# A change to a kernel

A Trainium2 kernel in raw Bass. Each change is traced through the code before it is run; then its result is given, and at the end why.

## The inputs

From the reference program:

~~~python
D_MODEL = 1024
BATCH = 1
SEQ = 256
DEPTH = 2
CTX_LEN = 256
GRID_W = 64
HEAD_DIM = 64
N_HEADS = 8
N_KV_HEADS = 2
GQA = N_HEADS // N_KV_HEADS
ATTN_WIDTH = N_HEADS * HEAD_DIM
KV_WIDTH = N_KV_HEADS * HEAD_DIM
WINDOW = 128
ATTN_BLOCK = 128
ATTN_SCALE = HEAD_DIM ** -0.5
ROPE_BASE = 10000.0
CONV_WIDTH = D_MODEL // 4
GM_WIDTH = D_MODEL // 4
GM_GROUPS = 4
GM_HEAD = GM_WIDTH // GM_GROUPS
CHUNK = 128
MIX_WIDTH = ATTN_WIDTH + CONV_WIDTH + GM_WIDTH
IN_WIDTH = ATTN_WIDTH + 2 * KV_WIDTH + 3 * CONV_WIDTH + 2 * GM_WIDTH
SPLIT_POINTS = (ATTN_WIDTH,
                ATTN_WIDTH + KV_WIDTH,
                ATTN_WIDTH + 2 * KV_WIDTH,
                ATTN_WIDTH + 2 * KV_WIDTH + CONV_WIDTH,
                ATTN_WIDTH + 2 * KV_WIDTH + 2 * CONV_WIDTH,
                ATTN_WIDTH + 2 * KV_WIDTH + 3 * CONV_WIDTH,
                ATTN_WIDTH + 2 * KV_WIDTH + 3 * CONV_WIDTH + GM_WIDTH)
N_GROUPS = 4
EXP_PER_GROUP = 8
TOP_K = 2
MOE_BLOCK = 128
def setup_inputs(seed=0):
    out = dict(first_inputs(seed))
    for name, value in second_inputs(seed + 1).items():
        if name != "x":
            out[name + "_2"] = value
    return out
def setup_inputs(seed=0):
    import zlib
    import numpy as np
    out = dict(_drawn_inputs(seed))
    spreads = {}
    factors = {'attn_sink': 8.0,
     'gm_bs': 5.396,
     'b_rg': 6.98,
     'b_re': 3.906,
     'swa_sinks_2': 8.0,
     'ssm_norm_w_2': 3.565,
     'norm_xq_w_2': 8.0,
     'norm_mem_w_2': 8.0}
    for name, (base, spread) in spreads.items():
        noise = np.random.default_rng([zlib.crc32(name.encode()), seed]).standard_normal(out[name].shape)
        drawn = base * np.exp(spread * noise) if base else spread * noise
        out[name] = __import__('jax').numpy.asarray(drawn.astype(out[name].dtype))
    for name, factor in factors.items():
        out[name] = (out[name] * factor).astype(out[name].dtype)
    return out
~~~

## The kernel

This version passes the check below. Parts that the changes do not touch are left out, as marked.

~~~python
from collections import defaultdict
from contextlib import ExitStack
import numpy as np
import concourse.bass as bass
from concourse import mybir
F32 = mybir.dt.float32
I32 = mybir.dt.int32
ALU = mybir.AluOpType
ACT = mybir.ActivationFunctionType
AX = mybir.AxisListType.X
P = 128
D = 1024
DC = D // P
DEPTH = 2
NX = 2
NH, HD, NKV = 8, 64, 2
GQA = NH // NKV
E = 32
NG, EPG = 4, 8
ALPHA = (2 * DEPTH) ** 0.25
EPS = 1e-6
QSCALE = HD ** -0.5
MEM_QSCALE = 256 ** -0.5
RING = 4
TILE = DC * 512
UNROLL = 4
OVERFLOW = tuple((2 * n - 1) // (P + 1) for n in (4 * P, 2 * P))
SLOT_BLOCKS = (8, 4)
XS_W = SLOT_BLOCKS[0] * P + P
ADA_TILES, IN_TILES, OUT_TILES, KV_TILES = 12, 4, 2, 4
IN2_TILES, OUT2_TILES, MEM_TILES = 12, 4, 5
STREAM = ("x0", "qb", "kb", "vb", "x1", "x2", "z0", "z1", "ga", "gb")
TURNED = ("x0", "x1", "x2", "qb", "kb")
_C = {}
_o = 0
for _n, _w in (("ident", 128), ("ustrict", 128), ("z0", 128), ("uincl", 128), ("ones", 128),
               ("z1", 128), ("causal", 128), ("none", 128), ("ge", 128), ("z2", 128),
               ("gt", 128), ("causal2", 128), ("iota", 128), ("tokid", 4), ("ropeA", 256),
               ("ropeB", 256)):
    _C[_n] = _o
    _o += _w
CONST_W = _o
def constants():
# ... lines 44 to 47 left out
    def put(name, v):
        v = np.asarray(v, np.float32)
        c[:, _C[name]:_C[name] + v.shape[1]] = v
    put("ident", i == j)
    put("ustrict", i < j)
    put("uincl", i <= j)
# ... lines 54 to 61 left out
    for t in range(NX):
# ... lines 63 to 65 left out
        col = (pos % 64).astype(np.float32)[:, None] * fr
        cos = np.concatenate([np.cos(row)] * 2 + [np.cos(col)] * 2, 1)
        sin = np.concatenate([-np.sin(row), np.sin(row), -np.sin(col), np.sin(col)], 1)
        o = _C["ropeA"] + t * 128
        c[:, o:o + 64], c[:, o + 64:o + 128] = cos, sin
        inv = np.float32(1.0) / (np.float32(10000.0) ** (np.arange(0, 64, 2, dtype=np.float32) / np.float32(64)))
        ang = pos.astype(np.float32)[:, None] * inv
        o = _C["ropeB"] + t * 128
        c[:, o:o + 64] = np.concatenate([np.cos(ang)] * 2, 1)
        c[:, o + 64:o + 128] = np.concatenate([-np.sin(ang), np.sin(ang)], 1)
    return c
def build(nc, d):
    with ExitStack() as ctx:
        program(nc, d, ctx)
def program(nc, d, ctx):
    def sb(name, shape, dt=F32):
        return ctx.enter_context(nc.sbuf_tensor(name, shape, dt))
    def sem(name):
        return ctx.enter_context(nc.semaphore(name))
    cst = sb("cst", [P, CONST_W])
    ring = sb("ring", [P, RING, DC, 512])
    S = sb("S", [P, 4, D])
    hb = sb("hb", [P, 4, D])
    hT = sb("hT", [P, 4 * D])
    modB = sb("modB", [P, 4, D])
# ... lines 91 to 100 left out
    SCR = 14900
    scr = sb("scr", [P, SCR])
    ps = ctx.enter_context(nc.psum_tensor("ps", [P, 8, 512], F32))
    def const(name, w=P, off=0):
        return cst[:, _C[name] + off:_C[name] + off + w]
    ident = const("ident")
    iota = const("iota")
    class Carve:
        def __init__(self, start=0):
            self.at = start
        def __call__(self, *shape):
            n = int(np.prod(shape))
            v = scr[:, self.at:self.at + n]
            self.at += n
            assert self.at <= SCR, self.at
            if len(shape) == 2:
                v = v.rearrange("p (a b) -> p a b", a=shape[0])
            if len(shape) == 3:
                v = v.rearrange("p (a b c) -> p a b c", a=shape[0], b=shape[1])
            return v
# ... lines 121 to 166 left out
    R = [cv(4, 128), cv(4, 128)]
    ov3 = cv(8, 32)
    ov4 = cv(8, 32)
    assert cv.at <= 4096, cv.at
    cv = Carve(4096)
    memT = cv(DC, 256)
# ... lines 173 to 182 left out
    kbT = cv(4, 256)
    xsn = scr[:, cv.at - 2048:cv.at].rearrange("p (a b) -> p a b", a=2)
    xp = cv(12, 259)
    xc = cv(12, 256)
# ... lines 187 to 192 left out
    W = sbuf_s
    W2 = sbuf_p
    cbm = sbuf_pT.rearrange("p a b c -> p (a b c)")[:, 0:512].rearrange("p (t g l) -> p t g l", t=2, g=2)
    stT = qaT.rearrange("p a b -> p (a b)").rearrange("p (g x) -> p g x", g=2)
    zB = modB[:, 0:2, :]
    gaB = modB[:, 2, :].rearrange("p (t x) -> p t x", t=2)
    gbB = modB[:, 3, :].rearrange("p (t x) -> p t x", t=2)
    mixB = hb[:, :, :].rearrange("p a b -> p (a b)").rearrange("p (t x) -> p t x", t=2)
    hB = S[:, 2:4, :]
    ydec = hB[:, 0, 0:512]
    class Cols:
        def __init__(self):
            self.at = 0
        def __call__(self, n):
            v = small[:, self.at:self.at + n]
            self.at += n
            assert self.at <= 1024
            return v
    col = Cols()
# ... lines 212 to 231 left out
    eacs = col(16)
    dst = col(16)
    cwB = col(48).rearrange("p (c k) -> p c k", c=12)
    cbB = col(12)
    ce = col(16).rearrange("p (c x) -> p c x", c=8)
    ov1 = col(8)
    nmem = col(16).rearrange("p (l c) -> p l c", l=2)
    mod_d = nc.dram_tensor("mod_scratch", (DEPTH, 2, 6 * D), F32, kind="Internal").ap()
    memT_d = nc.dram_tensor("memT_scratch", (DEPTH, P, 2048), F32, kind="Internal").ap()
    kv_d = nc.dram_tensor("kv_scratch", (DEPTH, P, TILE), F32, kind="Internal").ap()
    tok_d = nc.dram_tensor("tok_scratch", (512, D), F32, kind="Internal").ap()
    ys_d = nc.dram_tensor("ys_scratch", ((E + OVERFLOW[0]) * P, D), F32, kind="Internal").ap()
    ring_full = [sem(f"ring_full{i}") for i in range(RING)]
    acc_full, acc_free = sem("acc_full"), sem("acc_free")
    av_full, av_free = sem("av_full"), sem("av_free")
    mem_rows, mem_norm, mem_out, mem_in = sem("mem_rows"), sem("mem_norm"), sem("mem_out"), sem("mem_in")
    kv_out = sem("kv_out")
    norm_in, norm_used = sem("norm_in"), sem("norm_used")
    tp_full, tp_free = sem("tp_full"), sem("tp_free")
# ... lines 251 to 255 left out
    rows_out = sem("rows_out")
    mod_in = sem("mod_in")
# ... lines 258 to 289 left out
    def acc(n):
        return ps[:, n % 3, :]
    av_bank_ = ps[:, 3, :]
    def tpb(n):
        return ps[:, 4 + n % 2, :]
    def scb(n):
        return ps[:, 6 + n % 2, :]
    SEG_A = ADA_TILES + IN_TILES + OUT_TILES + KV_TILES
    SEG_B = IN2_TILES + OUT2_TILES + MEM_TILES
    baseA, baseM, baseB = [], [], []
# ... lines 300 to 316 left out
    def par_a(l, k):
        return 16 * (10 * l + k)
    def par_b(l):
        return 16 * (20 + 8 * (l + 1))
    def norm_b(l, k):
        return 16 * (2 * l + k + 1)
    def memory_tile(g):
        flat = ring[:, g % RING, :, :].rearrange("p c n -> p (c n)")
        return (flat[:, 0:2048].rearrange("p (c t) -> p c t", c=8),
                flat[:, 2048:4096].rearrange("p (t n) -> p t n", t=2))
    block = ctx.enter_context(nc.Block())
    @block.tensor
    def _(pe):
        T = defaultdict(int)
        mm = nc.tensor.matmul
        def acc_bank():
            if T["acc"] >= 3:
                pe.wait_ge(acc_free, T["acc"] - 2)
            T["acc"] += 1
            return acc(T["acc"] - 1)
        def av_bank():
            if T["av"] >= 1:
                pe.wait_ge(av_free, T["av"])
            T["av"] += 1
            return av_bank_
        def tp_bank():
            if T["tp"] >= 2:
                pe.wait_ge(tp_free, T["tp"] - 1)
            T["tp"] += 1
            return tpb(T["tp"] - 1)
        def sc_bank():
            if T["sc"] >= 2:
                pe.wait_ge(sc_free, T["sc"] - 1)
            T["sc"] += 1
            return scb(T["sc"] - 1)
        def tile(g):
            pe.wait_ge(ring_full[g % RING], 16 * (g // RING + 1))
            return ring[:, g % RING, :, :]
        def release(g):
            released[g] = (acc_full, T["acc"])
        def need(name, s, n=1):
            T[name] += n
            pe.wait_ge(s, T[name])
        def turn(chunks):
            bank = tp_bank()
            for i, c in enumerate(chunks):
                last = nc.tensor.transpose(bank[:, i * P:(i + 1) * P], c, ident)
            last.then_inc(tp_full, 1)
        def turn_rows(t, src, n):
            for c in range(0, n, 4):
                turn([src[:, (c + i) * P:(c + i + 1) * P] for i in range(min(4, n - c))])
        def rows_times(lhs, w, cols, n=DC):
            bank = acc_bank()
            for c in range(n):
                last = mm(bank[:, 0:cols], lhs(c), w(c), start=(c == 0), stop=(c == n - 1))
            last.then_inc(acc_full, 1)
        def attention(units, score, values, nkc, hw, fill=None, fills=0):
# ... lines 374 to 377 left out
            for i, (n, h) in enumerate(units):
# ... lines 379 to 382 left out
                if i < fills:
                    fill()
                pe.wait_ge(tp_free, T["tp"])
                if h % per == 0:
                    bank = av_bank()
# ... lines 388 to 393 left out
        def gqa_score(qT, kT, lo, hi):
            def score(n, h):
                bank = sc_bank()
                o = HD * (h % 2)
                mm(bank[:, 0:hi(n) - lo(n)], qT[o:o + HD, h // 2, n * P:(n + 1) * P],
                   kT[o:o + HD, h // GQA, lo(n):hi(n)], start=True, stop=True).then_inc(sc_full, 1)
            return score
        pe.wait_ge(const_in, 16 * 3)
        for l in range(DEPTH):
            g = baseA[l]
            nt = 4 if l < DEPTH - 1 else NX
            if l == 0:
                pe.wait_ge(c_ready, 1)
            for j in range(ADA_TILES):
                w = tile(g)
                bank = acc_bank()
                for c in range(DC):
                    for q in range(4):
                        last = mm(bank[32 * q:32 * q + 32, 0:P], cact32[:, c, :], w[:, c, q * P:(q + 1) * P],
                                  start=(c == 0), stop=(c == DC - 1))
                last.then_inc(acc_full, 1)
                release(g)
                g += 1
                if l == 0 and j == 5:
                    pe.wait_ge(mem_norm, 1)
                    for t in range(NX):
                        turn_rows(t, hb[:, t, :], DC)
            for t in range(4):
                need("h", h_ready)
                turn_rows(t, hb[:, t, :], DC)
            pe.wait_ge(tp_free, T["tp"])
            w = tile(g)
            for t in range(nt):
                rows_times(lambda c: hT8[:, c, t * P:(t + 1) * P], lambda c: w[:, c, :], 512)
            release(g)
# ... lines 429 to 448 left out
            for t in range(4):
# ... lines 450 to 452 left out
                turn([hb[:, t, 512 + i * P:512 + (i + 1) * P] for i in range(2)])
            pe.wait_ge(tp_free, T["tp"])
            need("v", v_ready)
            for t in range(nt):
# ... lines 457 to 468 left out
            for t in range(nt):
                need("h", h_ready)
                turn([hb[:, t, i * P:(i + 1) * P] for i in range(4)])
                turn([hb[:, t, (6 + i) * P:(7 + i) * P] for i in range(2)])
            pe.wait_ge(tp_free, T["tp"])
            need("v", v_ready)
            for j in range(OUT_TILES):
# ... lines 476 to 482 left out
            def memory_keys(k):
                w = tile(g + k // 2)
                bank = sc_bank()
                for q in range(2):
                    m = 2 * (k % 2) + q
                    for c in range(DC):
                        last = mm(bank[:, q * 256:(q + 1) * 256], w[:, c, m * P:(m + 1) * P], memT[:, c, :],
                                  start=(c == 0), stop=(c == DC - 1))
                last.then_inc(sc_full, 1)
                released[g + k // 2] = (sc_full, T["sc"])
            def memory_values(k):
                w = tile(g + 2 + k // 2)
                bank = sc_bank()
                t = k % 2
                for c in range(DC):
                    last = mm(bank, memT[:, c, t * P:(t + 1) * P], w[:, c, :], start=(c == 0), stop=(c == DC - 1))
                last.then_inc(sc_full, 1)
                released[g + 2 + k // 2] = (sc_full, T["sc"])
            for k in range(4):
                memory_keys(k)
            for t in range(nt):
                need("h", h_ready)
                turn_rows(t, hb[:, t, :], DC)
            pe.wait_ge(tp_free, T["tp"])
            pe.wait_ge(par_in, par_a(l, 10))
            for t in range(nt):
# ... lines 509 to 531 left out
            pe.wait_ge(av_free, T["av"])
            pe.wait_ge(tp_free, T["tp"])
            pe.wait_ge(sc_free, T["sc"])
            K0 = slot_blocks_before[l]
# ... lines 536 to 564 left out
            with pe.Fori(0, E // UNROLL) as i:
                for u in range(UNROLL):
                    p = u % 2
                    def moe_tile(k):
                        q = G0 + 3 * u + k
                        pe.wait_ge(ring_full[q % RING], i * 48 + 16 * (q // RING + 1))
                        return ring[:, q % RING, :, :]
                    b = i * UNROLL + (B0 + u)
                    pe.wait_ge(m_xc, i * UNROLL + (B0 + l + u + 1))
                    w = (moe_tile(0), moe_tile(1))
                    is_wide = pe.value_load(wide[0:1, bass.ds(i * UNROLL + u, 1)], min_val=0, max_val=1)
                    def up(flag):
                        for k, (bank, done) in enumerate(((p, m_h1), (2 + p, m_h3))):
                            products(bank, lambda c: w[k][:, c, :], DC, 512, lambda c: xgT[:, p, c, :],
                                     flag).then_inc(done, 1)
# ... lines 580 to 631 left out
        for l in range(DEPTH):
            g = baseB[l]
            for t in range(NX):
                need("h", h_ready)
                for c in (0, 4):
                    turn([hB[:, t, (c + i) * P:(c + i + 1) * P] for i in range(4)])
            pe.wait_ge(tp_free, T["tp"])
            def rows(g, t, cols, half=None):
                w = tile(g)
                if half in (None, 0):
                    T["open"] = acc_bank()
                for c in range(DC) if half is None else range(4 * half, 4 * half + 4):
                    last = mm(T["open"][:, 0:cols], hT16[:, c, t * P:(t + 1) * P], w[:, c, 0:cols],
                              start=(c == 0), stop=(c == DC - 1))
                if half in (None, 1):
                    last.then_inc(acc_full, 1)
                    release(g)
            def cols_T(g, part, half=None):
                w = tile(g)
                if half in (None, 0):
                    T["open"] = acc_bank()
                for q in range(2) if half is None else (half,):
                    m = 2 * part + q
                    for c in range(DC):
                        last = mm(T["open"][:, q * 256:(q + 1) * 256], w[:, c, m * P:(m + 1) * P], hT16[:, c, :],
                                  start=(c == 0), stop=(c == DC - 1))
                if half in (None, 1):
                    last.then_inc(acc_full, 1)
                    release(g)
            stream_at = g + 2
            def stream(k, half=None):
                (cols_T if STREAM[k // 2] in TURNED else lambda g, t, half: rows(g, t, 512, half))(
                    stream_at + k // 2, k % 2, half)
            def fill():
                stream(T["half"] // 2, T["half"] % 2)
                T["half"] += 1
# ... lines 668 to 673 left out
            for t in range(NX):
                need("qk", qk_ready)
                turn([mixB[:, t, i * P:(i + 1) * P] for i in range(4)])
                turn([mixB[:, t, 512 + i * P:512 + (i + 1) * P] for i in range(2)])
            pe.wait_ge(tp_free, T["tp"])
            attention([(n, h) for n in range(NX) for h in range(NH)],
                      gqa_score(qaT, kaT, lambda n: 0, lambda n: 256),
# ... lines 681 to 690 left out
            def fox_score(n, h):
                bank = sc_bank()
                o = HD * (h % 2)
                mm(bank[:, 0:256], qbT[o:o + HD, h // 2, n * P:(n + 1) * P], kbT[o:o + HD, h // 2, :],
                   start=True, stop=False)
                mm(bank[:, 0:256], spf[:, 0, h:h + 1].to_broadcast([P, P]), const("uincl", 256),
                   start=False, stop=False)
                mm(bank[:, 0:256], spf[:, 1, h:h + 1].to_broadcast([P, P]), const("z0", 256),
                   start=False, stop=True).then_inc(sc_full, 1)
# ... lines 700 to 715 left out
            need("v", v_ready)
            pe.wait_ge(tp_free, T["tp"])
            for q in range(2):
                bank = acc_bank()
                mm(bank, bmn[:, q * P:(q + 1) * P], xds[:, q * 512:(q + 1) * 512],
                   start=True, stop=True).then_inc(acc_full, 1)
            def decay(i):
                t, q4 = i // 4, i % 4
                bank = sc_bank()
                for q in range(4):
                    h = 4 * q4 + q
                    last = mm(bank[:, q * P:(q + 1) * P], dta[:, t, h:h + 1].to_broadcast([P, P]),
                              const("uincl"), start=True, stop=True)
                last.then_inc(sc_full, 1)
# ... lines 730 to 753 left out
            def mixed(n, t, k, bank):
                w = tile(g + 2 * k + n)
                for c in range(DC):
                    last = mm(bank, hT16[:, 8 * k + c, t * P:(t + 1) * P], w[:, c, :],
                              start=(k == 0 and c == 0), stop=(k == 1 and c == DC - 1))
                return last
            for t in range(NX):
                need("h", h_ready)
                for c in (0, 4):
                    turn([mixB[:, t, (c + i) * P:(c + i + 1) * P] for i in range(4)])
            pe.wait_ge(tp_free, T["tp"])
            banks = {}
            for n, t in ((0, 0), (0, 1), (1, 0)):
                banks[n, t] = acc_bank()
                mixed(n, t, 0, banks[n, t])
            for t in range(NX):
                need("h", h_ready)
                for c in (8, 12):
                    turn([mixB[:, t, (c + i) * P:(c + i + 1) * P] for i in range(4)])
            pe.wait_ge(tp_free, T["tp"])
            for n, t in ((0, 0), (0, 1), (1, 0)):
                mixed(n, t, 1, banks[n, t]).then_inc(acc_full, 1)
# ... lines 776 to 781 left out
            for t in range(NX):
                need("h", h_ready)
                for c in (0, 4):
                    turn([hB[:, t, (c + i) * P:(c + i + 1) * P] for i in range(4)])
            pe.wait_ge(tp_free, T["tp"])
            for j in range(2):
                for part in range(2):
                    cols_T(g + j, part)
            kmT, vm = memory_tile(g + 2)
            def mem_score(n, h):
                bank = sc_bank()
                for k in range(2):
                    last = mm(bank[:, 0:256], qmT[:, 2 * h + k, n * P:(n + 1) * P], kmT[:, 2 * h + k, :],
                              start=(k == 0), stop=(k == 1))
                last.then_inc(sc_full, 1)
# ... lines 797 to 801 left out
            for t in range(NX):
                need("h", h_ready)
                for c in (0, 4):
                    turn([mixB[:, t, (c + i) * P:(c + i + 1) * P] for i in range(4)])
            pe.wait_ge(tp_free, T["tp"])
            for j in range(2):
                for t in range(NX):
                    rows(g + 3 + j, t, 512)
    @block.sync
    def _(sp_):
        sp_.dma_start(cst[:, :], d["consts"]).then_inc(const_in, 16)
        sp_.dma_start(S[:, 0:2, :], d["x"].rearrange("(t p) n -> p t n", p=P)).then_inc(const_in, 16)
        sp_.dma_start(S[:, 2:4, :], d["ctx"].rearrange("(t p) n -> p t n", p=P)).then_inc(const_in, 16)
        def slot(g):
            if g >= RING:
                s, v = released[g - RING]
                sp_.wait_ge(s, v)
            return ring[:, g % RING, :, :].rearrange("p c n -> p (c n)")
        def dense(src, n, g):
            for i in range(n):
                dst = slot(g + i)
                sp_.dma_start(dst, src[i]).then_inc(ring_full[(g + i) % RING], 16)
        for l in range(DEPTH):
            dense(d["denseA"][l], SEG_A, baseA[l])
            G0, B0 = baseM[l], blocks_before[l]
            dense(d["moe"][l], 3 * UNROLL, G0)
            with sp_.Fori(0, E // UNROLL - 1) as i:
                for j in range(3 * UNROLL):
                    q = j - RING
                    s = (m_h1, m_h3, m_y)[q % 3]
                    sp_.wait_ge(s, i * UNROLL + (B0 + UNROLL + q // 3 + 1))
                    sp_.dma_start(ring[:, (G0 + j) % RING, :, :].rearrange("p c n -> p (c n)"),
                                  d["moe"][l][i * (3 * UNROLL) + (3 * UNROLL + j)]).then_inc(ring_full[(G0 + j) % RING], 16)
            o = ov[l]
            sp_.wait_ge(idx_ready, l + 1)
            n_over = sp_.value_load(ovid[0:1, 8:9], min_val=0, max_val=8)
            with sp_.If(n_over > 0):
                sp_.wait_ge(m_y, B0 + E)
                for j in range(OVERFLOW[l]):
                    if j > 0:
                        sp_.wait_ge(o["y"], j)
                    e = sp_.value_load(ovid[0:1, j:j + 1], min_val=0, max_val=E - 1)
                    for k, n in enumerate(("w1_in", "w3_in", "w2_in")):
                        sp_.dma_start(ring[:, (G0 + 3 * E + k) % RING, :, :].rearrange("p c n -> p (c n)"),
                                      d["moe"][l][e * 3 + k]).then_inc(o[n], 16)
                sp_.wait_ge(o["y"], OVERFLOW[l])
        for l in range(DEPTH):
            kv_at = IN2_TILES + OUT2_TILES + 2
            dense(d["denseB"][l], kv_at, baseB[l])
            at = baseB[l] + kv_at
            dst = slot(at)
            sp_.wait_ge(kv_out, 16 * (l + 1))
            sp_.dma_start(dst, kv_d[l]).then_inc(ring_full[at % RING], 16)
            dense(d["denseB"][l][kv_at:], SEG_B - kv_at - 1, at + 1)
        sp_.wait_ge(out_ready, 1)
        sp_.dma_start(d["out"].rearrange("(t p) n -> p t n", p=P), hb[:, 0:2, :]).then_inc(out_done, 16)
        sp_.wait_ge(out_done, 16)
    @block.gpsimd
    def _(pool):
        T = defaultdict(int)
        def load(dst, src, s):
            pool.dma_start(dst, src).then_inc(s, 16)
        def used(n=1):
            T["used"] += n
            pool.wait_ge(mod_used, T["used"])
        for p in range(2):
            load(idcol[0:1, p:p + 1], d["consts"].bitcast(I32)[0:1, 0:1], m_yw[p])
        load(hb[:, 0:2, :], d["mem_2"].rearrange("(t p) n -> p t n", p=P), mem_rows)
        load(nmem.rearrange("p l c -> p (l c)"), d["norm_mem_cols"], mem_rows)
        for l in range(DEPTH):
            nt = 4 if l < DEPTH - 1 else NX
            if l > 0:
                pool.wait_ge(phase, 2 * (2 * l))
            bada = d["b_ada"][l:l + 1, :].rearrange("a (n j x) -> a j n x", n=ADA_TILES, j=4)
            for j in range(4):
                load(mst[32 * j:32 * j + 32, :, :], bada[:, j, :, :].to_broadcast([32, ADA_TILES, P]), bada_in)
            if l == 0:
                load(cact[:, :, :].rearrange("p a b -> p (a b)"), d["cpack"], bada_in)
# ... lines 880 to 884 left out
            for half in range(2):
                T["rr"] += 1
                pool.wait_ge(rows_ready, T["rr"])
                sl = slice(half * ADA_TILES // 2, (half + 1) * ADA_TILES // 2)
                for r in range(2):
                    load(mod_d[l, r].rearrange("(n j x) -> j n x", n=ADA_TILES, j=4)[:, sl, :],
                         mst[r:P:32, sl, :], rows_out)
                T["ro"] += 32
                pool.wait_ge(rows_out, T["ro"])
                if half == 0:
                    for r in range(2):
                        for k in range(2):
                            load(modB[:, 2 * r + k, :],
                                 mod_d[l, r:r + 1, k * D:(k + 1) * D].to_broadcast([P, D]), mod_in)
            load(gmw.rearrange("p a b -> p (a b)"), d["gm_ws"][l], par_in)
            used()
            for r in range(2 if nt == 4 else 1):
                load(modB[:, r, :], mod_d[l, r:r + 1, 2 * D:3 * D].to_broadcast([P, D]), mod_in)
            used()
            for r in range(2 if nt == 4 else 1):
                for k in range(2):
                    load(modB[:, 2 * r + k, :],
                         mod_d[l, r:r + 1, (3 + k) * D:(4 + k) * D].to_broadcast([P, D]), mod_in)
            load(lnB[:, 0, :], d["ln2_g"][l:l + 1, :].to_broadcast([P, D]), par_in)
# ... lines 909 to 920 left out
            for r in range(2 if nt == 4 else 1):
                load(modB[:, r, :], mod_d[l, r:r + 1, 5 * D:6 * D].to_broadcast([P, D]), mod_in)
            pool.wait_ge(tok_out, T["to"])
            pool.wait_ge(idx_ready, l + 1)
            B0, K0 = blocks_before[l], slot_blocks_before[l]
            for k in range(SLOT_BLOCKS[l]):
                if k >= 4:
                    pool.wait_ge(rows_T, 3 * (K0 + k - 3))
                pool.indirect_dma_start(hb[:, k % 4, :], None, tok_d,
                                        bass.IndirectOffsetOnAxis(ap=slot_tok[:, k:k + 1], axis=0)
                                        ).then_inc(rows_in[k % 4], 16)
            with pool.Fori(0, E // UNROLL) as i:
                for u in range(UNROLL):
                    pool.wait_ge(m_ye, i * UNROLL + (B0 + u + 1))
                    pool.dma_start(ys_d[bass.ds(i * (UNROLL * P) + u * P, P), :],
                                   ysb[:, u % 2, :]).then_inc(m_yw[u % 2], 16)
            for p in range(2):
# ... lines 938 to 956 left out
        def mixer_params(l):
            load(lnB[:, 1, :], d["ssm_norm_w_2"][l:l + 1, :].to_broadcast([P, D]), par_in)
            load(snk, d["swa_sinks_2"][l:l + 1, :].to_broadcast([P, NH]), par_in)
            load(bfd[:, 0:8], d["b_forget_2"][l:l + 1, :].to_broadcast([P, 8]), par_in)
            load(bfd[:, 8:24], d["dt_bias_2"][l:l + 1, :].to_broadcast([P, 16]), par_in)
            load(aneg, d["a_log_2"][l:l + 1, :].to_broadcast([P, 16]), par_in)
            load(dskip, d["d_skip_2"][l:l + 1, :].to_broadcast([P, 16]), par_in)
            load(cwB.rearrange("p a b -> p (a b)"), d["conv_w_2"][l], par_in)
            load(cbB, d["conv_b_2"][l], par_in)
# ... lines 966 to 979 left out
    def _(act):
        T = defaultdict(int)
        A = nc.scalar.activation
        def copy_turned(out, n, scale=None):
            T["tp"] += 1
            act.wait_ge(tp_full, T["tp"])
            src = tpb(T["tp"] - 1)[:, 0:n * P].rearrange("p (c x) -> p c x", c=n)
            A(out, src, ACT.Copy, scale=1.0 if scale is None else scale).then_inc(tp_free, 1)
        def for_dve(f):
            T["d2a"] += 1
            act.wait_ge(dve_to_act, T["d2a"])
            f().then_inc(act_to_dve, 1)
# ... lines 992 to 1004 left out
        def leave():
            for_dve(lambda: A(mx[:, 1:2], mx[:, 1:2], ACT.Copy))
            act.wait_ge(act_to_dve, T["d2a"])
            act.sem_inc(phase, 1)
        for l in range(DEPTH):
            nt = 4 if l < DEPTH - 1 else NX
            if l == 0:
# ... lines 1012 to 1015 left out
                A(ce, cact[:, :, :], ACT.Exp, scale=-1.0).then_inc(c_exp, 1)
                act.wait_ge(mem_rows, 32)
                for t in range(NX):
                    last = A(hb[:, 2 + t, :], hb[:, t, :], ACT.Square, accum_out=rstd[:, t:t + 1])
                last.then_inc(act_to_dve, 1)
                for_dve(lambda: A(rstd[:, 0:NX], rstd[:, 0:NX], ACT.Sqrt))
                T["d2a"] += 1
                act.wait_ge(dve_to_act, T["d2a"])
                for t in range(NX):
                    last = A(hb[:, t, :], hb[:, t, :], ACT.Copy, scale=rstd[:, t:t + 1])
                last.then_inc(mem_norm, 1)
                act.wait_ge(tp_free, 4)
                for k in range(DEPTH):
                    act.dma_start(memT_d[k], hT[:, 2048 * k:2048 * (k + 1)]).then_inc(mem_out, 16)
                T["tp"] += 4
                act.wait_ge(mem_out, 32)
            for t in range(4):
                for c in (0, 4):
                    copy_turned(hT8[:, c:c + 4, t * P:(t + 1) * P], 4)
            for t in range(4):
                if t < nt:
                    copy_turned(qTA[:, :, t * P:(t + 1) * P], 4, QSCALE)
                copy_turned(kTA[:, :, t * P:(t + 1) * P], 2)
            for_dve(lambda: A(guv[:, 0:nt, :], guv[:, 0:nt, :], ACT.Gelu_apprx_tanh))
# ... lines 1040 to 1048 left out
            def memory_out(k):
                act.wait_ge(sc_full, T["sc"] + 1)
                A(kv_new[:, k // 4, (k % 4) * 512:(k % 4 + 1) * 512] if k < 4 else
                  kv_new[:, 1, (k % 2) * D + (k - 4) // 2 * 512:(k % 2) * D + (k - 4) // 2 * 512 + 512],
                  scb(T["sc"]), ACT.Copy).then_inc(sc_free, 1)
                T["sc"] += 1
# ... lines 1055 to 1074 left out
            def expert_tokens(p, index, done):
                at = act.value_load(starts[0:1, index], min_val=0, max_val=SLOT_BLOCKS[l] * P)
                A(xgT[:, p, 0:3, :], xs_lo[:, :, bass.ds(at, P)], ACT.Copy)
                A(xgT[:, p, 3:8, :], xs_hi[:, :, bass.ds(at, P)], ACT.Copy).then_inc(done, 1)
            expert_tokens(0, slice(0, 1), m_xc)
            with act.Fori(0, E // UNROLL) as i:
# ... lines 1081 to 1102 left out
        def silu(buf):
            for_dve(lambda: A(buf, buf, ACT.Silu))
        def softplus_exps(i):
            if i == 1:
                for_dve(lambda: A(sp[1][:, :, :], sp[1][:, :, :], ACT.Exp, scale=-1.0))
                for_dve(lambda: A(aneg, aneg, ACT.Exp))
# ... lines 1109 to 1146 left out
    def _(dve):
        T = defaultdict(int)
        V = nc.vector
        def step(ins):
            T["dve"] += 1
            ins.then_inc(dve_step, 1)
            dve.wait_ge(dve_step, T["dve"])
        def go(ins):
            T["dve"] += 1
            ins.then_inc(dve_step, 1)
        def done():
            dve.wait_ge(dve_step, T["dve"])
        def tell(ins, s):
            T[s.name] += 1
            ins.then_inc(s, 1)
            dve.wait_ge(s, T[s.name])
        def tt(out, a, b, op):
            return V.tensor_tensor(out, a, b, op)
        def ts(out, a, s1, s2, op0, op1=None):
            if op1 is None:
                return V.tensor_scalar(out, a, s1, None, op0)
            return V.tensor_scalar(out, a, s1, s2, op0, op1)
        def stt(out, a, s, b, op0, op1):
            return V.scalar_tensor_tensor(out=out, in0=a, scalar=s, in1=b, op0=op0, op1=op1)
        def acc_job():
            T["acc"] += 1
            dve.wait_ge(acc_full, T["acc"])
            return acc(T["acc"] - 1)
        def read(ins):
            tell(ins, acc_free)
        def by_act(ins=None):
            if ins is None:
                ins = V.tensor_copy(mx[:, 1:2], mx[:, 0:1])
            ins.then_inc(dve_to_act, 1)
            T["a2d"] += 1
            dve.wait_ge(act_to_dve, T["a2d"])
# ... lines 1183 to 1198 left out
        def av_job():
            T["av"] += 1
            dve.wait_ge(av_full, T["av"])
            return av_bank_
        def attention(units, nk, masks, cq, sink, heads, hw, finish, extra=None):
            per = 512 // hw
            lag = min(2, per // 2)
            def close(i):
                n, hq = units[i][0], units[i][1] // per
                hs = slice(hq * per, (hq + 1) * per)
                dve.wait_ge(p_ready, T["p"] + i + 1)
                if sink:
                    step(tt(esk, snk, nm[:, n, hs], ALU.add))
                    by_act()
                    step(tt(rsum[:, n, hs], rsum[:, n, hs], esk, ALU.add))
                step(V.reciprocal(rinv[:, n, hs], rsum[:, n, hs]))
                bank = av_job().rearrange("p (h x) -> p h x", h=per)
                finish(n, hq, bank, rinv[:, n, hs].unsqueeze(2).to_broadcast([P, per, hw]))
# ... lines 1217 to 1245 left out
            T["p"] += len(units)
        def layer_norm(nt, src, width):
            for t in range(nt):
                for c in range(0, width, 512):
                    k = c // 512
                    step(V.bn_stats(bst[:, 6 * k:6 * k + 6], src(t)[:, c:min(width, c + 512)]))
                step(V.bn_aggr(mv[:, t, :], bst[:, 0:6 * ((width + 511) // 512)]))
            by_act(ts(rstd[:, 0:nt], mv[:, 0:nt, 1], EPS, None, ALU.add))
            step(V.reciprocal(rstd[:, 0:nt], rstd[:, 0:nt]))
        def norm_affine(nt):
            layer_norm(nt, lambda t: S[:, t, :], D)
            for t in range(nt):
                go(ts(S[:, t, :], S[:, t, :], mv[:, t, 0:1], rstd[:, t:t + 1], ALU.subtract, ALU.mult))
            done()
            for k, op in ((0, ALU.mult), (1, ALU.add)):
                for t in range(nt):
                    go(tt(S[:, t, :], S[:, t, :], lnB[:, k, :], op))
                done()
        def rms(src, scratch):
            for t in range(NX):
                step(tt(scratch(t), src(t), src(t), ALU.mult))
                step(V.tensor_reduce(rstd[:, t:t + 1], scratch(t), AX, ALU.add))
            by_act(ts(rstd[:, 0:NX], rstd[:, 0:NX], 1.0 / D, EPS, ALU.mult, ALU.add))
            step(V.reciprocal(rstd[:, 0:NX], rstd[:, 0:NX]))
        def leave():
            by_act()
            dve.sem_inc(phase, 1)
            T["phase"] += 2
            dve.wait_ge(phase, T["phase"])
        def modulate(nt, s):
            for t in range(nt):
                r = 2 * (t // 2)
                step(stt(hb[:, t, :], modB[:, r + 1, :], 1.0, S[:, t, :], ALU.add, ALU.mult))
                tell(tt(hb[:, t, :], hb[:, t, :], modB[:, r, :], ALU.add), s)
        step(V.memset(mx[:, :], 0.0))
        step(V.memset(small[:, 1023:1024], 0.0))
# ... lines 1282 to 1288 left out
        for l in range(DEPTH):
            nt = 4 if l < DEPTH - 1 else NX
            dve.wait_ge(bada_in, 16 * (5 + 4 * l))
            for j in range(ADA_TILES):
                bank = acc_job()
                read(tt(mst[:, j, :], bank[:, 0:P], mst[:, j, :], ALU.add))
                if j % 6 == 5:
                    tell(V.tensor_copy(mx[0:1, 1:2], mx[0:1, 0:1]), rows_ready)
                if l == 0 and j == 5:
                    T["a2d"] += 1
                    dve.wait_ge(act_to_dve, T["a2d"])
                    by_act(ts(rstd[:, 0:NX], rstd[:, 0:NX], 1.0 / D, EPS, ALU.mult, ALU.add))
                    V.reciprocal(rstd[:, 0:NX], rstd[:, 0:NX]).then_inc(dve_to_act, 1)
                    for i in range(4):
                        t, c = i // 2, 4 * (i % 2)
                        dve.wait_ge(tp_full, i + 1)
                        for k in range(DEPTH):
                            wide_mem = hT[:, 2048 * k:2048 * (k + 1)].rearrange("p (c t) -> p c t", c=DC)
                            ins = tt(wide_mem[:, c:c + 4, t * P:(t + 1) * P],
                                     tpb(i).rearrange("p (c x) -> p c x", c=4),
                                     nmem[:, k, c:c + 4].unsqueeze(2).to_broadcast([P, 4, P]), ALU.mult)
                            tell(ins, tp_free) if k == 1 else go(ins)
                    done()
            T["mod"] += 16 * 4
            dve.wait_ge(mod_in, T["mod"])
            modulate(4, h_ready)
            tell(V.tensor_copy(mx[0:1, 1:2], mx[0:1, 0:1]), mod_used)
            for t in range(nt):
                bank = acc_job()
# ... lines 1318 to 1364 left out
            def put_rows(n, hq, bank, inv):
                tell(tt(hb[:, n, 0:512].rearrange("p (h x) -> p h x", h=NH), bank, inv, ALU.mult), av_free)
                tell(V.tensor_copy(mx[:, 1:2], mx[:, 0:1]), h_ready)
# ... lines 1368 to 1405 left out
            def bc(v, n):
                return v[:, 0:nt].unsqueeze(2).to_broadcast([P, nt, n])
            def io(n, off=0):
                return iota[:, off:off + n].unsqueeze(1).to_broadcast([P, nt, n])
            def first_max(out, val, m, tmp, tmp1, n):
                step(V.tensor_reduce(m[:, 0:nt], val, AX, ALU.max))
                step(tt(tmp, val, bc(m, n), ALU.is_equal))
                step(ts(tmp, tmp, -64.0, None, ALU.mult))
                step(tt(tmp, tmp, io(n), ALU.add))
                step(V.tensor_reduce(tmp1[:, 0:nt], tmp, AX, ALU.min))
                step(tt(out, tmp, bc(tmp1, n), ALU.is_equal))
# ... lines 1417 to 1598 left out
            def conv(j, k):
                for c in range(4 * j, 4 * j + 4):
                    y = xc[:, c, :]
                    if k == 3:
                        go(ts(y, xp[:, c, 3:259], cwB[:, c, 3:4], cbB[:, c:c + 1], ALU.mult, ALU.add))
                    else:
                        go(stt(y, xp[:, c, k:k + 256], cwB[:, c, k:k + 1], y, ALU.mult, ALU.add))
                done()
# ... lines 1607 to 1633 left out
            def beside_a(i):
                softplus(i)
                if i >= 4 and i % 2 == 0:
                    take(i // 2 - 1)
                if i in (9, 11, 13, 15):
                    conv(0, (3, 0, 1, 2)[(i - 9) // 2])
            def beside_b(i):
                if i >= 4 and i % 2 == 0:
                    take(i // 2 + 7)
                if 5 <= i < 13:
                    conv(1 + (i - 5) // 4, (3, 0, 1, 2)[(i - 5) % 4])
# ... lines 1645 to 1655 left out
            def put_a(n, hq, bank, inv):
                out = mixB[:, n, 0:512].rearrange("p (h x) -> p h x", h=NH)
                tell(tt(out, bank, inv, ALU.mult), av_free)
# ... lines 1659 to 1665 left out
            def put_b(n, hq, bank, inv):
                out = mixB[:, n, 512:1024].rearrange("p (h x) -> p h x", h=NH)
                tell(tt(out, bank, inv, ALU.mult), av_free)
# ... lines 1669 to 1749 left out
            def put_m(n, hq, bank, inv):
                out = mixB[:, n, hq * 512:(hq + 1) * 512].rearrange("p (h x) -> p h x", h=2)
                tell(tt(out, bank, inv, ALU.mult), av_free)
                if hq == 1:
                    tell(V.tensor_copy(mx[:, 1:2], mx[:, 0:1]), h_ready)
# ... lines 1755 to 1765 left out
        tell(V.tensor_copy(mx[:, 1:2], mx[:, 0:1]), out_ready)
def _tile(w):
    out = np.zeros((P, DC, 512), w.dtype)
    out[:, :, :w.shape[1]] = w.reshape(DC, P, -1).transpose(1, 0, 2)
    return out.reshape(P, TILE)
def _cols(w, n=512):
    return [_tile(w[:, i:i + n]) for i in range(0, w.shape[1], n)]
def _layout(a):
    o = {"consts": constants()}
    o["x"], o["ctx"], o["mem_2"] = a["x"][0], a["ctx"][0], a["mem_2"][0]
    o["cpack"] = np.stack([a["c"][0].reshape(DC, P).T, a["c_ctx"].reshape(DC, P).T], 2).reshape(P, 2 * DC)
    dA, dB, moe = [], [], []
    for l in range(DEPTH):
        w = a["w_in"][l]
        dA.append(np.stack(
            _cols(a["w_ada"][l])
            + [_tile(w[:, 0:512]), _tile(np.concatenate([w[:, 512:768], w[:, 1536:1792]], 1)),
               _tile(np.concatenate([w[:, 1792:2048], w[:, 768:1024]], 1)), _tile(w[:, 1024:1536])]
            + _cols(a["w_out"][l]) + _cols(a["w_mk_2"][l]) + _cols(a["w_mv_2"][l])))
        w = a["w_in_2"][l]
        o2 = a["w_out_2"][l]
        dB.append(np.stack(
            [_tile(np.concatenate([w[:, 512:768], w[:, 2816:2824], w[:, 5896:5912]], 1)), _tile(w[:, 0:512])]
            + [_tile(w[:, i:i + 512]) for i in (4360, 1280, 1792, 2304, 4872, 5384, 3336, 3848, 768, 2824)]
            + [_tile(o2[k * D:(k + 1) * D, n * 512:(n + 1) * 512]) for k in range(2) for n in range(2)]
            + _cols(a["w_mq_2"][l]) + _cols(a["w_mo_2"][l])))
    o["denseA"], o["denseB"] = np.stack(dA), np.stack(dB)
    moe = np.empty((DEPTH, E, 3, P, TILE), np.float32)
    for k, n in enumerate(("w1", "w3")):
        moe[:, :, k] = a[n].reshape(DEPTH, E, DC, P, 512).transpose(0, 1, 3, 2, 4).reshape(DEPTH, E, P, TILE)
    moe[:, :, 2] = a["w2"].reshape(DEPTH, E, 4, P, D).transpose(0, 1, 3, 2, 4).reshape(DEPTH, E, P, TILE)
    o["moe"] = moe.reshape(DEPTH, 3 * E, P, TILE)
    for n in ("b_ada", "attn_sink", "ln1_g", "ln1_b", "ln2_g", "ln2_b", "norm_mix_w_2", "ssm_norm_w_2",
              "swa_sinks_2", "b_forget_2", "dt_bias_2", "a_log_2", "d_skip_2", "norm_xq_w_2",
              "final_norm_w_2"):
        o[n] = a[n]
    o["norm_mem_cols"] = a["norm_mem_w_2"].reshape(DEPTH, DC, P).transpose(2, 0, 1).reshape(P, DEPTH * DC)
    o["gm_ws"] = a["gm_ws"].transpose(0, 3, 1, 2).reshape(DEPTH, P, 4 * P)
    o["gm_bs"] = a["gm_bs"].transpose(0, 2, 1)
    o["conv_w"] = a["conv_w"].reshape(DEPTH, 3, 2, P).transpose(0, 3, 2, 1).reshape(DEPTH, P, 6)
    o["conv_w_2"] = a["conv_w_2"].reshape(DEPTH, 4, 12, P).transpose(0, 3, 2, 1).reshape(DEPTH, P, 48)
    o["conv_b_2"] = a["conv_b_2"].reshape(DEPTH, 12, P).transpose(0, 2, 1)
    wr = np.concatenate([a["w_rg"], a["w_re"]], 2)
    o["w_route"] = wr.reshape(DEPTH, DC, P, 36).transpose(0, 2, 1, 3).reshape(DEPTH, P, DC * 36)
    o["b_route"] = np.concatenate([a["b_rg"], a["b_re"]], 1)
    return o
def kernel(**inputs):
# ... lines 1813 to 1816 left out
    for name, v in _layout({k: np.asarray(v) for k, v in inputs.items()}).items():
        v = np.ascontiguousarray(v)
        arrays[f"in_{name}"] = v
        d[name] = nc.dram_tensor(f"in_{name}", v.shape, mybir.dt.from_np(v.dtype), kind="ExternalInput").ap()
    d["out"] = nc.dram_tensor("out_0", (NX * P, D), F32, kind="ExternalOutput").ap()
    build(nc, d)
    r = _run(nc, [arrays], core_ids=[0])
    return r.results[0]["out_0"].reshape(1, NX * P, D)
~~~

## The check

Each version is built for the chip and then run in the instruction-level simulator with its race detector on. The run must end, and the outputs must be finite and agree with the reference within bounds. A version can fail by a data race, a semaphore race, a deadlock, NaN or inf, wrong values, a read of memory that it has not written, or a refusal by the build. The simulator fills memory that was never written with NaN and refuses most reads of bytes that still belong to an earlier tile.

## Change 1, to the kernel above

~~~diff
--- before.py
+++ after.py
@@ -31,6 +31,8 @@
 IN2_TILES, OUT2_TILES, MEM_TILES = 12, 4, 5
 STREAM = ("x0", "qb", "kb", "vb", "x1", "x2", "z0", "z1", "ga", "gb")
 TURNED = ("x0", "x1", "x2", "qb", "kb")
+MEM_KV = (16, 17, 18, 19)
+ORDER_B = (1, 0, 9, 3, 4, 5, 10, 11, 7, 8, 2, 6, 12, 14, 13, 15, 20, 21, 22, 23)
 _C = {}
 _o = 0
 for _n, _w in (("ident", 128), ("ustrict", 128), ("z0", 128), ("uincl", 128), ("ones", 128),
@@ -199,6 +201,7 @@
     gbB = modB[:, 3, :].rearrange("p (t x) -> p t x", t=2)
     mixB = hb[:, :, :].rearrange("p a b -> p (a b)").rearrange("p (t x) -> p t x", t=2)
     hB = S[:, 2:4, :]
+    nmem_rows = modB[0:DEPTH * DC, 0, 0:P]
     ydec = hB[:, 0, 0:512]
     class Cols:
         def __init__(self):
@@ -416,6 +419,8 @@
                 g += 1
                 if l == 0 and j == 5:
                     pe.wait_ge(mem_norm, 1)
+                    nc.tensor.transpose(tp_bank()[:, 0:DEPTH * DC], nmem_rows,
+                                        ident[0:DEPTH * DC, 0:DEPTH * DC]).then_inc(tp_full, 1)
                     for t in range(NX):
                         turn_rows(t, hb[:, t, :], DC)
             for t in range(4):
@@ -820,11 +825,12 @@
         def dense(src, n, g):
             for i in range(n):
                 dst = slot(g + i)
-                sp_.dma_start(dst, src[i]).then_inc(ring_full[(g + i) % RING], 16)
+                sp_.dma_start(dst, src(i)).then_inc(ring_full[(g + i) % RING], 16)
         for l in range(DEPTH):
-            dense(d["denseA"][l], SEG_A, baseA[l])
+            dense(lambda i: d["denseA"][l][i] if i < SEG_A - KV_TILES else d["denseB"][l][MEM_KV[i - SEG_A + KV_TILES]],
+                  SEG_A, baseA[l])
             G0, B0 = baseM[l], blocks_before[l]
-            dense(d["moe"][l], 3 * UNROLL, G0)
+            dense(lambda i: d["moe"][l][i], 3 * UNROLL, G0)
             with sp_.Fori(0, E // UNROLL - 1) as i:
                 for j in range(3 * UNROLL):
                     q = j - RING
@@ -847,12 +853,12 @@
                 sp_.wait_ge(o["y"], OVERFLOW[l])
         for l in range(DEPTH):
             kv_at = IN2_TILES + OUT2_TILES + 2
-            dense(d["denseB"][l], kv_at, baseB[l])
+            dense(lambda i: d["denseB"][l][ORDER_B[i]], kv_at, baseB[l])
             at = baseB[l] + kv_at
             dst = slot(at)
             sp_.wait_ge(kv_out, 16 * (l + 1))
             sp_.dma_start(dst, kv_d[l]).then_inc(ring_full[at % RING], 16)
-            dense(d["denseB"][l][kv_at:], SEG_B - kv_at - 1, at + 1)
+            dense(lambda i: d["denseB"][l][ORDER_B[kv_at + i]], SEG_B - kv_at - 1, at + 1)
         sp_.wait_ge(out_ready, 1)
         sp_.dma_start(d["out"].rearrange("(t p) n -> p t n", p=P), hb[:, 0:2, :]).then_inc(out_done, 16)
         sp_.wait_ge(out_done, 16)
@@ -867,7 +873,7 @@
         for p in range(2):
             load(idcol[0:1, p:p + 1], d["consts"].bitcast(I32)[0:1, 0:1], m_yw[p])
         load(hb[:, 0:2, :], d["mem_2"].rearrange("(t p) n -> p t n", p=P), mem_rows)
-        load(nmem.rearrange("p l c -> p (l c)"), d["norm_mem_cols"], mem_rows)
+        load(nmem_rows, d["norm_mem_w_2"].rearrange("l (c p) -> (l c) p", p=P), mem_rows)
         for l in range(DEPTH):
             nt = 4 if l < DEPTH - 1 else NX
             if l > 0:
@@ -1024,10 +1030,10 @@
                 for t in range(NX):
                     last = A(hb[:, t, :], hb[:, t, :], ACT.Copy, scale=rstd[:, t:t + 1])
                 last.then_inc(mem_norm, 1)
-                act.wait_ge(tp_free, 4)
+                act.wait_ge(tp_free, 5)
                 for k in range(DEPTH):
                     act.dma_start(memT_d[k], hT[:, 2048 * k:2048 * (k + 1)]).then_inc(mem_out, 16)
-                T["tp"] += 4
+                T["tp"] += 5
                 act.wait_ge(mem_out, 32)
             for t in range(4):
                 for c in (0, 4):
@@ -1299,13 +1305,15 @@
                     dve.wait_ge(act_to_dve, T["a2d"])
                     by_act(ts(rstd[:, 0:NX], rstd[:, 0:NX], 1.0 / D, EPS, ALU.mult, ALU.add))
                     V.reciprocal(rstd[:, 0:NX], rstd[:, 0:NX]).then_inc(dve_to_act, 1)
+                    dve.wait_ge(tp_full, 1)
+                    tell(V.tensor_copy(nmem.rearrange("p l c -> p (l c)"), tpb(0)[:, 0:DEPTH * DC]), tp_free)
                     for i in range(4):
                         t, c = i // 2, 4 * (i % 2)
-                        dve.wait_ge(tp_full, i + 1)
+                        dve.wait_ge(tp_full, i + 2)
                         for k in range(DEPTH):
                             wide_mem = hT[:, 2048 * k:2048 * (k + 1)].rearrange("p (c t) -> p c t", c=DC)
                             ins = tt(wide_mem[:, c:c + 4, t * P:(t + 1) * P],
-                                     tpb(i).rearrange("p (c x) -> p c x", c=4),
+                                     tpb(i + 1).rearrange("p (c x) -> p c x", c=4),
                                      nmem[:, k, c:c + 4].unsqueeze(2).to_broadcast([P, 4, P]), ALU.mult)
                             tell(ins, tp_free) if k == 1 else go(ins)
                     done()
@@ -1781,14 +1789,16 @@
             _cols(a["w_ada"][l])
             + [_tile(w[:, 0:512]), _tile(np.concatenate([w[:, 512:768], w[:, 1536:1792]], 1)),
                _tile(np.concatenate([w[:, 1792:2048], w[:, 768:1024]], 1)), _tile(w[:, 1024:1536])]
-            + _cols(a["w_out"][l]) + _cols(a["w_mk_2"][l]) + _cols(a["w_mv_2"][l])))
+            + _cols(a["w_out"][l])))
         w = a["w_in_2"][l]
         o2 = a["w_out_2"][l]
         dB.append(np.stack(
-            [_tile(np.concatenate([w[:, 512:768], w[:, 2816:2824], w[:, 5896:5912]], 1)), _tile(w[:, 0:512])]
-            + [_tile(w[:, i:i + 512]) for i in (4360, 1280, 1792, 2304, 4872, 5384, 3336, 3848, 768, 2824)]
-            + [_tile(o2[k * D:(k + 1) * D, n * 512:(n + 1) * 512]) for k in range(2) for n in range(2)]
-            + _cols(a["w_mq_2"][l]) + _cols(a["w_mo_2"][l])))
+            [_tile(w[:, 0:512]), _tile(np.concatenate([w[:, 512:768], w[:, 2816:2824], w[:, 5896:5912]], 1)),
+             _tile(w[:, 768:1280]), _tile(w[:, 1280:1792]), _tile(w[:, 1792:2304]), _tile(w[:, 2304:2816]),
+             _tile(w[:, 2824:3336]), _tile(w[:, 3336:3848]), _tile(w[:, 3848:4360]), _tile(w[:, 4360:4872]),
+             _tile(w[:, 4872:5384]), _tile(w[:, 5384:5896])]
+            + [_tile(o2[k * D:(k + 1) * D, n * 512:(n + 1) * 512]) for n in range(2) for k in range(2)]
+            + _cols(a["w_mk_2"][l]) + _cols(a["w_mv_2"][l]) + _cols(a["w_mq_2"][l]) + _cols(a["w_mo_2"][l])))
     o["denseA"], o["denseB"] = np.stack(dA), np.stack(dB)
     moe = np.empty((DEPTH, E, 3, P, TILE), np.float32)
     for k, n in enumerate(("w1", "w3")):
@@ -1796,10 +1806,9 @@
     moe[:, :, 2] = a["w2"].reshape(DEPTH, E, 4, P, D).transpose(0, 1, 3, 2, 4).reshape(DEPTH, E, P, TILE)
     o["moe"] = moe.reshape(DEPTH, 3 * E, P, TILE)
     for n in ("b_ada", "attn_sink", "ln1_g", "ln1_b", "ln2_g", "ln2_b", "norm_mix_w_2", "ssm_norm_w_2",
-              "swa_sinks_2", "b_forget_2", "dt_bias_2", "a_log_2", "d_skip_2", "norm_xq_w_2",
+              "swa_sinks_2", "b_forget_2", "dt_bias_2", "a_log_2", "d_skip_2", "norm_xq_w_2", "norm_mem_w_2",
               "final_norm_w_2"):
         o[n] = a[n]
-    o["norm_mem_cols"] = a["norm_mem_w_2"].reshape(DEPTH, DC, P).transpose(2, 0, 1).reshape(P, DEPTH * DC)
     o["gm_ws"] = a["gm_ws"].transpose(0, 3, 1, 2).reshape(DEPTH, P, 4 * P)
     o["gm_bs"] = a["gm_bs"].transpose(0, 2, 1)
     o["conv_w"] = a["conv_w"].reshape(DEPTH, 3, 2, P).transpose(0, 3, 2, 1).reshape(DEPTH, P, 6)
~~~

### Trace

1. The hunks, in order.
 - New tuples `MEM_KV` and `ORDER_B`.
 - `nmem_rows = modB[0:16, 0, 0:128]`, an alias on 16 partitions of `modB`.
 - PE, l = 0, j = 5: one more transpose, `nmem_rows` into a tp bank, with `tp_full` +1.
 - SP: `dense` takes a function. `denseA` ends after w_out, the key/value tiles come from `denseB` through `MEM_KV`, and `denseB` is read through `ORDER_B`.
 - Pool: the norm weights load into `nmem_rows` instead of `nmem`, still on `mem_rows`.
 - ACT: `tp_free` wait 4 becomes 5, and `T["tp"]` advances by 5.
 - DVE: waits `tp_full` 1, copies `tpb(0)[:, 0:16]` into `nmem`, increments `tp_free`; its four later jobs shift by one.
 - Host: `denseB` is repacked in column order, `norm_mem_cols` is dropped and `norm_mem_w_2` is passed.

2. Does `ORDER_B` restore the old tile order? The old first two tiles were the 512:768 composite and 0:512, now indices 1 and 0. The old starts 4360, 1280, 1792, 2304, 4872, 5384, 3336, 3848, 768, 2824 sit at new indices 9, 3, 4, 5, 10, 11, 7, 8, 2, 6. `ORDER_B[0:12]` is exactly that. The new output tiles are (n0,k0), (n0,k1), (n1,k0), (n1,k1) at 12 to 15, and the order 12, 14, 13, 15 gives k outer and n inner, as before.

3. The tail: w_mk_2 is at 16, 17, w_mv_2 at 18, 19, w_mq_2 at 20, 21, w_mo_2 at 22, 23. `kv_at` = 12 + 4 + 2 = 18, so the first call ends with 20, 21. The second call has 21 - 18 - 1 = 2 tiles, `ORDER_B[18]` = 22 and `ORDER_B[19]` = 23. `SEG_A` = 12 + 4 + 2 + 4 = 22; i = 18 is not denseB until i >= 18, where `MEM_KV[i - 18]` gives 16 to 19 for i = 18 to 21. `denseA` holds 12 + 4 + 2 = 18 tiles. The lambdas over `l` run inside the same trip, so late binding does no harm. The data agree.

4. Is the new load of the right shape? `norm_mem_w_2` is [2, 1024]; "(l c) p" with p = 128 gives 16 rows of 128, matching the 16 partitions and 128 columns. Row l*8 + c becomes column l*8 + c after the transpose, which is the layout of `nmem.rearrange("p l c -> p (l c)")`. The name is added to the tuple of passed arrays.

5. Is the transpose legal? The input spans 16 partitions by 128 columns in SBUF, the identity is 16 by 16, and the output is 128 partitions by 16 fp32 columns of one PSUM bank. The DVE then copies PSUM to SBUF, which the Trainium skill's PSUM page allows. All fit.

6. Do the tp counts hold? PE: transposes 0 to 4, where index 0 is the new one and 1 to 4 are the memory chunks; index 2 waits `tp_free` 1, index 3 waits 2, index 4 waits 3. DVE: waits `tp_full` 1, frees bank 4 with `tp_free` 1; then waits 2, 3, 4, 5 and reads `tpb(1)` to `tpb(4)`, freeing 2 to 5. ACT: waits `tp_free` 5 before storing `hT`, then sets `T["tp"]` = 5, so its next `copy_turned` waits `tp_full` 6 and reads `tpb(5)`, PE's next bank. The counts close with no cycle.

7. Is `nmem` written before it is read, and are the rows loaded before the transpose? The DVE's `tell` waits for the copy's own `tp_free`. ACT waits `mem_rows` 32, both Pool loads complete, before the chain ending in `last.then_inc(mem_norm, 1)`; PE waits `mem_norm` 1 before the transpose. So the write of `nmem_rows` precedes the read.

8. Who else writes `modB[0:16, 0, 0:128]` early? Pool, in layer 0, half 0: `pool.wait_ge(rows_ready, T["rr"])` with value 1, two stores of `mst` into `mod_d`, `pool.wait_ge(rows_out, T["ro"])` with 32, then `load(modB[:, 2 * r + k, :], mod_d[...].to_broadcast([P, D]), mod_in)`. With r = 0, k = 0 this writes `modB[:, 0, :]` on all 128 partitions, covering the 16 rows of `nmem_rows`. Does anything hold that load until PE has read them?

9. The DVE at j = 5: `read(tt(mst...))`, then `if j % 6 == 5: tell(..., rows_ready)`, and only after that the `l == 0 and j == 5` block. That block waits for ACT's squares, calls `by_act` for the square root, and issues the reciprocal with `dve_to_act`. ACT then runs two 1024-wide `ACT.Copy` instructions and raises `mem_norm`, and only then does PE transpose `nmem_rows`. So `rows_ready` = 1 comes before the chain that leads to the read, and does not follow from it.

10. Can Pool's other waits carry the order? `rows_out` 32 counts only the two stores of `mod_d`, which read `mst`. Neither those stores nor `rows_ready` depend on `mem_norm`, `tp_full` or `tp_free`. In the other direction, PE's transpose waits `mem_norm` and its matmuls' ring and acc semaphores, none of which follows from `mod_in`. The first DVE wait on `mod_in` comes after all twelve ada tiles. The five unprinted Pool lines before the half loop are untouched by the diff; no printed line there orders the two accesses.

11. What does the overlap do? The PE read of partitions 0 to 15 and the DMA write to the same bytes stand after one common event, `rows_ready`, on two branches. One branch has an ACT square root and two copies, the other a DMA round trip and a broadcast load. The Trainium skill's DMA page says, of two DMAs, that a completion semaphore is the ordering a kernel has; here no semaphore that follows PE's read is awaited. If the write lands first, `nmem` gets shift values in place of norm weights, but the unordered pair exists whichever wins.

12. Other users of the region: the later `modB` loads of the layer follow `mod_used`, after `modulate`, which waits `mod_in` 64. Those are unaffected, and the ring releases keep their indices.

13. Weighing: the packing, tile order and semaphore counts close. The reuse of `modB` as a staging buffer does not, because Pool's half-0 broadcast into `modB[:, 0, :]` is released by `rows_ready` alone while PE's transpose waits on a later chain. Wrong values are a possible consequence, but the unordered pair is present on every schedule, so a data race on SBUF between DMA write and PE read is the forecast.

Verdict before the run: it fails with a data race (chance of passing: 6 in 100).

### Result

The version failed with a data race.

~~~text
RaceCondition: Single-core race (core 0)
WRITE(modB) without proper synchronization with prior op READ(modB) which is PE instruction #193, but this WRITE is only synchronized with PE instructions through #192. The current op is SDMA packets on SWDGE queue 0 (qPoolDynamic) engines 0,1,2,3,4,5,6,7,8,9,10,11,12,13,14,15 (#16 on engine 0).
Prior Instruction I-256 :  PE Matmult wait:S[mem_norm]>=1 out=[dt.float32@ps_set+2048:[[4096, 128], [1, 16]]] in=[dt.float32@cst_set:[[2180, 16], [1, 16]], dt.float32@modB_set:[[4096, 16], [1, 128]]] start_tensor_calc=True stop_tensor_calc=True is_transpose=True tile_size=(32, 128) tile_position=(0, 0)  update:S[tp_full]++1
Current Instruction I-6884 :  PL DMACopy wait:S[rows_out]>=32 out=[dt.float32@modB_set:[[4096, 128], [1, 1024]]] in=[dt.float32@mod_scratch_set:[[0, 128], [1, 1024]]] queue=qPoolDynamic mode=Copy oob_is_err=True cce_op=AluOpType.bypass single_packet=False ant_dge_precooked=False  update:S[mod_in]+=16
~~~

## Trying a fix

Steps 8 to 11 found it: Matmult #193 reads `modB` after `mem_norm`, while Pool's copy waits only for `rows_out` 32, ordered through PE #192. Pool must wait for the transpose's `tp_full` in layer 0, which keeps the staging place.

~~~diff
--- before.py
+++ after.py
@@ -899,4 +899,6 @@
                 pool.wait_ge(rows_out, T["ro"])
                 if half == 0:
+                    if l == 0:
+                        pool.wait_ge(tp_full, 1)
                     for r in range(2):
                         for k in range(2):
~~~

The first `tp_full` increment belongs to the transpose that reads `nmem_rows`, so every `modB` load now follows that read. Later increments are PE's own and come after the counted one. Of Pool's work, `mem_norm` needs only loads that Pool issued before, and the first wait on `mod_in` follows all ada tiles, so no printed line closes a cycle. The tp counts already close. A second fault in the repacking or in left-out lines is the remaining risk, and it is small. Chance of passing: 92 in 100.

The patched version passed the check.

The run confirms that the added wait cures the race; the patched version was not run on a chip. All four half-0 `modB` loads of layer 0 now wait, though only the one into `modB[:, 0, :]` overlaps the staged rows, so their overlap with the `mem_norm` chain is given up. "waits only for `rows_out` 32" leaves out Pool's earlier `rows_ready` wait. "every `modB` load now follows that read" is false: `load(nmem_rows, ...)` precedes it.

## Why change 1 failed

The deciding rule comes from the message, and the Trainium skill's architecture page agrees: engines synchronise only through semaphores, and unsynchronised access to the same memory is a real hazard. Before the change the norm weights went into `nmem`, its own columns of `small`, so `modB` had no such early reader. A chip could transpose modulation values as norm weights, giving wrong numbers; not run.

The trace in hindsight. Steps 8 to 10 decided it, and they hold: they name the half-0 broadcast load, place `rows_ready` before the `mem_norm` chain and show that `rows_out` 32 covers only the stores of `mst`. Step 13's "released by `rows_ready` alone" is false: the load also waits for `rows_out` 32, as steps 8 and 10 say, though that wait does not order the pair. Recounted: `ORDER_B`, 18 `denseA` tiles, `tp_full` 1 to 5 and `tp_free` 5 all agree.

The patched version keeps the repacking, the new counts and the transpose, so the doubts of steps 2 to 7 are settled for the simulator. Step 10 rests partly on five unprinted Pool lines, which the failing run shows add no such order. No second fault showed.

To carry over. When a change borrows an existing buffer as staging, list every later writer of those bytes and check that its wait follows from the new reader's completion, not merely from an earlier event in the same code block.
